# A change to a kernel

A Trainium2 kernel in Tile. Each change is traced through the code before it is run; then its result is given, and at the end why.

## The inputs

From the reference program:

~~~python
D_MODEL = 1024
BATCH = 1
SEQ = 512
DEPTH = 2
D_FF = 2816
MLSTM_HEADS = 4
MLSTM_HEAD_DIM = 64
MLSTM_WIDTH = MLSTM_HEADS * MLSTM_HEAD_DIM
MLSTM_CHUNK = 64
SSM_HEADS = 8
SSM_HEAD_DIM = 64
SSM_WIDTH = SSM_HEADS * SSM_HEAD_DIM
SSM_STATE = 128
SSM_GROUPS = 2
SSM_CONV = 4
SSM_CONV_DIM = SSM_WIDTH + 2 * SSM_GROUPS * SSM_STATE
SSM_CHUNK = 128
DIFF_HEADS = 4
DIFF_QK_DIM = 32
DIFF_V_DIM = 64
DIFF_WIDTH = DIFF_HEADS * DIFF_V_DIM
Q_BLOCK = 128
REL_BUCKETS = 32
REL_MAX_DIST = 128
D_MIX = MLSTM_WIDTH + SSM_WIDTH + DIFF_WIDTH
IN_SPLIT_SIZES = (MLSTM_WIDTH, MLSTM_WIDTH, MLSTM_WIDTH, MLSTM_WIDTH, MLSTM_HEADS, MLSTM_HEADS,
                  SSM_WIDTH, SSM_CONV_DIM, SSM_HEADS,
                  2 * DIFF_HEADS * DIFF_QK_DIM, 2 * DIFF_HEADS * DIFF_QK_DIM, DIFF_WIDTH)
D_IN = sum(IN_SPLIT_SIZES)
NORM_EPS = 1e-6
DEPTH_2 = 1
GRID_W = 64
CTX_LEN = 256
MIX_WIDTH = D_MODEL
DN_WIDTH = MIX_WIDTH // 2
DN_HEADS = 4
DN_HEAD_DIM = DN_WIDTH // DN_HEADS
def setup_inputs(seed=0):
    out = dict(first_inputs(seed))
    for name, value in second_inputs(seed + 1).items():
        if name != "x":
            out[name + "_2"] = value
    return out
def setup_inputs(seed=0):
    import zlib
    import numpy as np
    out = dict(_drawn_inputs(seed))
    spreads = {}
    factors = {'ssm_conv_b': 5.277,
     'ctx_2': 6.973,
     'c_ctx_2': 8.0,
     'b_mod_2': 8.0,
     'norm1_2': 8.0,
     'norm2_2': 8.0,
     'a_log_2': 3.73,
     'dn_norm_2': 8.0,
     'pool_scale_2': 4.297,
     'norm_f_2': 2.827}
    for name, (base, spread) in spreads.items():
        noise = np.random.default_rng([zlib.crc32(name.encode()), seed]).standard_normal(out[name].shape)
        drawn = base * np.exp(spread * noise) if base else spread * noise
        out[name] = __import__('jax').numpy.asarray(drawn.astype(out[name].dtype))
    for name, factor in factors.items():
        out[name] = (out[name] * factor).astype(out[name].dtype)
    return out
~~~

## The kernel

This version passes the check below. Parts that the changes do not touch are left out, as marked.

~~~python
import math
from contextlib import ExitStack
import numpy as np
import concourse.bacc as bacc
import concourse.bass as bass
import concourse.tile as tile
from concourse import mybir
from concourse.bass_utils import run_bass_kernel_spmd
F32 = mybir.dt.float32
F32R = mybir.dt.float32r
I32 = mybir.dt.int32
AF = mybir.ActivationFunctionType
OP = mybir.AluOpType
# ... lines 14 to 16 left out
S = 512
# ... lines 18 to 24 left out
def f32(t):
    return t.bitcast(F32)
def split(g, hi, lo, src):
    g.nc.scalar.copy(hi, src)
    g.nc.vector.tensor_sub(lo, src, f32(hi))
def load_w(g, src, cols, n=128, k=None):
    kt = src.shape[0] // 128
    k = k or kt
    raw = g.wraw.tile([128, 8 * WC], F32, name="wraw")[:, :kt * cols].rearrange("p (k c) -> p k c", c=cols)
    g.nc.sync.dma_start(raw, src.rearrange("(k p) c -> p k c", p=128))
    parts = []
    for k0 in range(0, kt, k):
        for c0 in range(0, cols, n):
            hi = g.wsp.tile([128, 4 * WC], F32R, name="whi")[:, :k * n].rearrange("p (k c) -> p k c", c=n)
# ... lines 39 to 42 left out
def mm3(g, out, lhs, rhs, k_list, pump=None):
# ... lines 44 to 57 left out
    nc.vector.tensor_scalar(i, x.bitcast(I32), 1, None, op0=OP.logical_shift_right)
# ... lines 59 to 69 left out
def row_stats(g, sqs, nt, pool):
# ... lines 71 to 81 left out
    pb = sm(g)
# ... lines 83 to 91 left out
def scaled_x(g, w, more=None):
# ... lines 93 to 96 left out
    sums = []
# ... lines 98 to 109 left out
def ffn(g, norm_w, w_gate, w_up, w_down, side, groups, steps, more=None):
# ... lines 111 to 113 left out
    for nch in groups:
        hs = []
        for c in range(c0, c0 + nch):
            wg = load_w(g, w_gate[:, c * 256:(c + 1) * 256], 256)
            wu = load_w(g, w_up[:, c * 256:(c + 1) * 256], 256)
            for m in range(2):
# ... lines 120 to 125 left out
                pu = fm_proj(g, xh, xl, wu[m])
# ... lines 127 to 145 left out
def bc(ap, shape):
    return ap.to_broadcast(shape)
# ... lines 148 to 181 left out
def fm_proj(g, xh, xl, w, c0=0, ks=range(NK), k0=0, pump=None):
    p = g.ps_m.tile([128, 512], F32, name="mm")
    wh, wl = w
    cs = slice(c0, c0 + 128)
# ... lines 186 to 202 left out
def sm(g):
    return g.ps_s.tile([128, 512], F32, name="sm")
def mixer(g, L, w_in, w_out):
    nc, M = g.nc, g.mix
    V = g.V[L]
    xh, xl, rt, rb = scaled_x(g, V["mix_norm"])
    load_rows(g, L)
    g.scr = lambda: M.tile([128, S + 4], F32, name="scr", bufs=14)
# ... lines 211 to 252 left out
    def scale_qk():
        pt = sm(g)
# ... lines 255 to 259 left out
        for t in (2, 3, 0, 1):
# ... lines 261 to 264 left out
            parts = [g.scr()[:, :S].bitcast(F32R) for _ in range(2)]
# ... lines 266 to 275 left out
    def gates():
# ... lines 277 to 286 left out
        pc = sm(g)
# ... lines 288 to 293 left out
        cs = M.tile([128, 80], F32, name="cs")
# ... lines 295 to 392 left out
def ssd(g, V, fm, G, ys):
# ... lines 394 to 399 left out
    def product(todo):
# ... lines 401 to 403 left out
        py = sm(g)
# ... lines 405 to 416 left out
        if c0 < NT - 1:
# ... lines 418 to 422 left out
            if c0:
                nc.vector.tensor_mul(h8(new), h8(prev), bc(etot[:, c0, :, None], [128, 8, 64]))
                nc.vector.tensor_add(new, new, pst)
            else:
                nc.scalar.copy(new, pst)
            prev = new
    for c in range(NT):
        ts = slice(c * 128, (c + 1) * 128)
        px = sm(g)
        for t in range(4):
            nc.tensor.transpose(px[:, t * 128:(t + 1) * 128], fm[t][:, ts], g.ident)
        xc = h8(g.scr()[:, :S])
        nc.vector.tensor_mul(xc, h8(px), bc(spl[:, c, 0:8][:, :, None], [128, 8, 64]))
        nc.vector.tensor_mul(h8(ysd[c]), h8(px), bc(V["D"][:, :, None], [128, 8, 64]))
        bt = xcd = None
        if c < NT - 1:
            pb = sm(g)
            for q in range(2):
                nc.tensor.transpose(pb[:, q * 128:(q + 1) * 128], fm[4 + q][:, ts], g.ident)
            bt = g.scr()[:, :256].rearrange("p (a b) -> p a b", a=2)
            nc.scalar.copy(bt, pb[:, 0:256].rearrange("p (a b) -> p a b", a=2))
            xcd = h8(g.scr()[:, :S])
            nc.gpsimd.tensor_mul(xcd, xc, bc(dec_in[:, c, :, None], [128, 8, 64]))
# ... lines 446 to 449 left out
        cb = g.scr()[:, :256].rearrange("p (a b) -> p a b", a=2)
        nc.scalar.copy(cb, pcb[:, 0:256].rearrange("p (a b) -> p a b", a=2))
        es = []
        for q in range(2):
            pa = sm(g)
            e = g.scr()[:, :S].rearrange("p (h d) -> p h d", h=4)
            for h in range(4):
                hh = 4 * q + h
                nc.tensor.matmul(pa[:, h * 128:(h + 1) * 128], bc(dtA[:, c, hh:hh + 1], [128, 128]), g.triu,
                                 start=True, stop=True)
                nc.vector.scalar_tensor_tensor(e[:, h, :], pa[:, h * 128:(h + 1) * 128], acs[:, c, hh:hh + 1], g.mneg,
                                               op0=OP.subtract, op1=OP.min)
            nc.scalar.activation(e, e, AF.Exp)
            nc.vector.tensor_mul(e, e, bc(cb[:, q:q + 1, :], [128, 4, 128]))
# ... lines 464 to 472 left out
    while G.get("z") != 2:
        yield
    ssq = M.tile([128, NT, 2], F32, name="ssq")
    sq = g.scr()[:, :256]
# ... lines 477 to 484 left out
    for c in range(NT):
        for q in range(2):
            y = ys[1 + q][:, c, :]
            nc.vector.scalar_tensor_tensor(y, y, srn[:, c, q:q + 1], V["snorm"][:, q * 256:(q + 1) * 256],
# ... lines 489 to 491 left out
def mlstm(g, gt, G, qk, vx, ycat):
# ... lines 493 to 496 left out
    pt = sm(g)
    for i in range(NT):
        nc.tensor.transpose(pt[0:4, i * 128:(i + 1) * 128], a[:, i, :], g.ident)
    aT = g.scr()[0:4, :S]
    nc.vector.tensor_copy(aT, pt[0:4, :])
# ... lines 502 to 505 left out
    for i in range(NT):
        nc.tensor.transpose(pg[:, 4 * i:4 * i + 4], Gr[:, i * 128:(i + 1) * 128], g.ident[0:4, 0:4])
# ... lines 508 to 513 left out
    def product(h, P):
        pn = sm(g)
        for i in range(NT):
            for j in range(i + 1):
                nc.tensor.matmul(pn[:, 66 * i:66 * i + 66], P[j][:, (i - j) * 128:(i - j + 1) * 128], vx[:, j, h, :],
                                 start=(j == 0), stop=(j == i))
        nc.scalar.copy(num[:, h], pn[:, 0:264].rearrange("p (c d) -> p c d", d=66))
        nsq = g.scr()[:, :256].rearrange("p (c d) -> p c d", d=64)
# ... lines 522 to 524 left out
    for h in range(4):
        pr = slice(64 * (h % 2), 64 * (h % 2) + 64)
        pG = sm(g)
        nc.tensor.matmul(pG, bc(g.ident[0:4, h:h + 1], [4, 128]), Gr, start=True, stop=True)
        P = []
        for j in range(NT):
            W = S - 128 * j
            d = g.scr()[:, :W]
            js = slice(j * 128, (j + 1) * 128)
# ... lines 534 to 536 left out
            if W > 128:
                nc.scalar.activation(d[:, 128:], pG[:, 128 * (j + 1):], AF.Exp, scale=-1.0, bias=a[:, j, h:h + 1])
            pq = sm(g)
            nc.tensor.matmul(pq[:, :W], qk[1, h // 2][pr, js], qk[0, h // 2][pr, j * 128:], start=True, stop=True)
            nc.vector.tensor_mul(d, d, pq[:, :W])
# ... lines 542 to 562 left out
    for h in range(4):
        nc.vector.tensor_mul(num[:, h, :, 0:64], num[:, h, :, 0:64], bc(mrn[:, h, :, None], [128, NT, 64]))
        y = ycat[:, :, h * 64:(h + 1) * 64]
        nc.gpsimd.tensor_mul(y, y, num[:, h, :, 0:64])
def attention(g, V, ks, qkd, dv, ycat):
# ... lines 568 to 573 left out
    def load_q(m):
        for r, i in enumerate((0, 0, 1)):
            src = qkd[i, m % 2, :, (m // 2) * 128:(m // 2 + 1) * 128].rearrange("(g p) t -> p g t", p=32)
            nc.sync.dma_start(f32(qt)[32 * r:32 * r + 32, m % 2], src)
# ... lines 578 to 580 left out
    for n in range(len(units) + 3):
        if n >= 3:
# ... lines 583 to 585 left out
            aT = aTs.pop(n - 3)
# ... lines 587 to 589 left out
            if h == 3:
                o = ycat[:, i, :]
                nc.scalar.copy(o, po[:, 0:256])
                sq = g.scr()[:, :256]
                nc.scalar.activation(sq, o, AF.Square)
                nc.vector.reduce_sum(oss[:, i, :], sq.rearrange("p (h d) -> p h d", h=4), axis=AX.X)
        if 2 <= n < len(units) + 2:
            i, h = units[n - 2]
            W = 128 * (i + 1)
            pr = prs.pop(n - 2)
            pT = sm(g)
            for j in range(i + 1):
                nc.tensor.transpose(pT[:, j * 128:(j + 1) * 128], pr[:, j * 128:(j + 1) * 128], g.ident)
            aT = g.scr()[:, :S]
            nc.scalar.copy(aT[:, 0:W], pT[:, 0:W])
            aTs[n - 2] = aT
        if n < len(units):
# ... lines 607 to 609 left out
            W = 128 * (i + 1)
            pr = [g.scr()[:, 0:W] for _ in range(2)]
            mx = M.tile([128, 2], F32, name="amx", bufs=2)
            su = M.tile([128, 2], F32, name="asu", bufs=2)
            for e in range(2):
                p = sm(g)
                nc.tensor.matmul(p[:, :W], qt[0:96, h // 2, 2 * (h % 2) + e], ks[2 * h + e][0:96, 0:W],
                                 start=True, stop=True)
                nc.vector.tensor_tensor_reduce(pr[e], p[:, :W], g.bias[:, h, S - W:], 1.0, -3e38,
# ... lines 619 to 624 left out
            nc.vector.tensor_scalar(pr[1], pr[1], su[:, 1:2], V["nlam"], op0=OP.mult, op1=OP.mult)
# ... lines 626 to 632 left out
    for i in range(NT):
        o = ycat[:, i, :].rearrange("p (h d) -> p h d", h=4)
        nc.vector.tensor_mul(o, o, bc(orn[:, i, :, None], [128, 4, 64]))
        nc.gpsimd.tensor_mul(o, o, bc(V["subln"][:, None, :], [128, 4, 64]))
def modulation(g, I):
    nc, P = g.nc, g.sd
# ... lines 639 to 645 left out
    nc.vector.tensor_add(fold, g.ident[:, 0:32], g.ident[:, 32:64])
    nc.vector.tensor_add(fold, fold, g.ident[:, 64:96])
    nc.vector.tensor_add(fold, fold, g.ident[:, 96:128])
    for b in range(3):
        accs = [P.tile([128, 2048], F32, name=f"macc{i}") for i in range(2 if b == 0 else 1)]
        for k in range(NK):
            w = P.tile([128, 2048], F32, name="mw", bufs=2)
            nc.sync.dma_start(w, I["w_mod"][k * 128:(k + 1) * 128, b * 2048:(b + 1) * 2048])
            for i, acc in enumerate(accs):
# ... lines 655 to 660 left out
        for i, acc in enumerate(accs):
# ... lines 662 to 669 left out
            dst = g.modc if i else g.mod[:, 16 * b:16 * b + 16]
            nc.vector.tensor_add(dst, p[:, 0:16], v["b_mod"][:, 16 * b:16 * b + 16])
def norm_mod(g, xs, n, norm, shift, scale, hi, lo, pool, ring):
    nc = g.nc
    nt = n // 128
# ... lines 675 to 681 left out
    rt, rb = row_stats(g, (acc, sq), nt, pool)
# ... lines 683 to 700 left out
def delta_gates(g, ab, nt, pool, pre):
    nc = g.nc
    def t(n):
        return pool.tile([128, nt, 8], F32, name=pre + n, bufs=1)
    r = {}
    u, la = t("gu"), t("la")
    nc.vector.tensor_add(u, ab[:, :, 0:8], bc(g.V2["dt_bias"][:, None, :], [128, nt, 8]))
    softplus(g, la, u, pool)
    nc.vector.tensor_mul(la, la, bc(g.V2["negA"][:, None, :], [128, nt, 8]))
    nc.vector.tensor_scalar(la, la, -127.0, None, op0=OP.max)
    be = t("be")
    nc.scalar.activation(be, ab[:, :, 8:16], AF.Exp, scale=-1.0)
    nc.vector.tensor_scalar(be, be, 1.0, None, op0=OP.add)
    nc.vector.reciprocal(be, be)
    a, rest = t("a"), t("rest")
# ... lines 716 to 725 stand in the diff
        for d, tri in ((0, g.triu), (1, g.tril)):
            nc.tensor.matmul(pv[:, 0, i, :, 4 * d:4 * d + 4], tri, src[:, :, 4 * d:4 * d + 4], start=True, stop=True)
# ... lines 728 to 733 stand in the diff
    nc.vector.tensor_add(ex[:, 1], sums[:, 0, 0], sums[:, 0, 1])
    nc.vector.tensor_add(ex[:, 2], sums[:, 1, 0], sums[:, 1, 1])
    nc.vector.tensor_sub(ex[:, 3], sums[:, 0, 1], sums[:, 1, 1])
    nc.scalar.activation(ex, ex, AF.Exp)
    r["etot"], r["eg"] = ex[:, 2], ex[:, 0]
    r["neg_eg"], r["beta"], r["nbeta"], r["btail"] = t("neg"), t("bex"), t("nbe"), t("bt")
    nc.vector.tensor_scalar(r["neg_eg"], ex[:, 0], -1.0, None, op0=OP.mult)
# ... lines 741 to 743 left out
    r["tri"], r["id"] = g.tri_r, g.id_r
    return r
def hv(t):
    return t.rearrange("p (h d) -> p h d", h=4)
CS = 8 * (16 * 128 + 16)
def matrices(t):
    return bass.AP(tensor=t.tensor, offset=t.offset, ap=[[128, 128], [CS, 8], [1, 128]])
def prep_keys(g, kraw, nt, P, kt, kf):
    nc = g.nc
    pq = sm(g)
    for h in range(4):
        sq = P["scr"]()[:, :nt * 128]
        nc.scalar.activation(sq, kraw[h], AF.Square)
        for c in range(nt):
            nc.tensor.matmul(pq[:, 4 * c + h:4 * c + h + 1], sq[:, c * 128:(c + 1) * 128], g.ones[:, 0:1],
                             start=True, stop=True)
    st = P["pool"].tile([128, nt, 4], F32, name=P["pre"] + "kst")
    nc.vector.tensor_scalar(st, pq[:, 0:4 * nt].rearrange("p (c h) -> p c h", h=4), 1e-6, None, op0=OP.add)
    rn = P["pool"].tile([128, nt, 4], F32, name=P["pre"] + "krn")
    rsqrt(g, rn, st, P["pool"], P["pre"] + "k")
    yield
    for c in range(nt):
        p = sm(g)
        for h in range(4):
            nc.tensor.transpose(p[:, h * 128:(h + 1) * 128], kraw[h][:, c * 128:(c + 1) * 128], g.ident)
        nc.vector.tensor_mul(hv(kt[c]), hv(p), bc(rn[:, c, :, None], [128, 4, 128]))
        yield
    for c in range(nt):
        p = sm(g)
        for h in range(4):
            nc.tensor.transpose(p[:, h * 128:(h + 1) * 128], kt[c][:, h * 128:(h + 1) * 128], g.ident)
        nc.scalar.copy(kf[c], p)
        yield
def turn_values(g, vraw, nt, vt):
    for c in range(nt):
        p = sm(g)
        for h in range(4):
            g.nc.tensor.transpose(p[:, h * 128:(h + 1) * 128], vraw[h][:, c * 128:(c + 1) * 128], g.ident)
        g.nc.scalar.copy(vt[c], p)
        yield
def delta_round(g, cs, kf, gates, P, out, q=None):
    nc, pool = g.nc, P["pool"]
# ... lines 786 to 809 stand in the diff
        yield
    scr = g.dscr[g.dn % 2]
    g.dn += 1
    nc.sync.dma_start(matrices(scr[0]), Q)
    if q is not None:
        while len(q) < 4:
# ... lines 816 to 826 stand in the diff
    out["b"] = True
    D = pool.tile([64, 16, 16], F32, name="dl_D", bufs=1)
    X = pool.tile([64, 16, 16], F32, name="dl_X", bufs=P["xb"])
    XT = pool.tile([64, 16, 16], F32, name="dl_XT", bufs=P["xb"])
    def blocks(t, m0):
        a = scr[t]
        return bass.AP(tensor=a.tensor, offset=a.offset + m0 * CS, ap=[[CS // 8, 32], [128, 16], [1, 16]])
    nc.sync.dma_start(D[0:32], blocks(0, 0))
    nc.sync.dma_start(XT[32:64], blocks(0, 4))
    nc.vector.tensor_copy(D[32:64], XT[32:64].rearrange("p a b -> p b a"))
    nc.gpsimd.tensor_copy(X.rearrange("p a b -> p (a b)"), g.eye16[0:64, :])
    yield
    for i in range(1, 16):
        t = P["scr"]()[0:64, :256]
        tv = t[:, :i * i].rearrange("p (a b) -> p a b", b=i)
        nc.vector.tensor_mul(tv, X[:, 0:i, 0:i].rearrange("p j c -> p c j"), bc(D[:, 0:i, i][:, None, :], [64, i, i]))
        nc.vector.reduce_sum(X[:, i, 0:i], tv, axis=AX.X)
        if i % 4 == 3:
            yield
    nc.vector.tensor_copy(XT, X.rearrange("p a b -> p b a"))
    for t, m0, src in ((1, 0, X), (2, 4, X), (2, 0, XT), (1, 4, XT)):
        nc.sync.dma_start(blocks(t, m0), src[8 * m0:8 * m0 + 32])
# ... lines 849 to 881 stand in the diff
    U, at = res["u"], res.get("at")
    def four(lhs, rhs):
        p = sm(g)
        for h in range(4):
            hs = slice(h * 128, (h + 1) * 128)
            nc.tensor.matmul(p[:, hs], lhs(h, hs), rhs(h, hs), start=True, stop=True)
        return p
    def scaled(dst, p, col, add):
        for h in range(4):
            hs = slice(h * 128, (h + 1) * 128)
            nc.vector.scalar_tensor_tensor(dst[:, hs], p[:, hs], col(h), add[:, hs], op0=OP.mult, op1=OP.add)
    x, u, ud = {}, {}, {}
    for d, c in enumerate(cs):
        if st[d] is None:
            x[d] = vt[c]
            continue
        x[d] = P["scr"]()[:, :S]
        p = four(lambda h, hs: kf[c][:, hs], lambda h, hs: st[d][:, hs])
        scaled(x[d], p, lambda h: gates["neg_eg"][:, c, 4 * d + h:4 * d + h + 1], vt[c])
    yield
    for d, c in enumerate(cs):
        p = four(lambda h, hs: U[:, 4 * d + h, :], lambda h, hs: x[d][:, hs])
        if not last:
            ud[d] = P["scr"]()[:, :S]
            nc.vector.tensor_mul(hv(ud[d]), hv(p), bc(gates["btail"][:, c, 4 * d:4 * d + 4][:, :, None], [128, 4, 128]))
        if q is not None:
            u[d] = P["scr"]()[:, :S]
            nc.scalar.copy(u[d], p)
    yield
    old = list(st)
    if not last:
        for d, c in enumerate(cs):
            p = four(lambda h, hs: kt[c][:, hs], lambda h, hs: ud[d][:, hs])
            n = P["s"](d)
            if st[d] is None:
                nc.scalar.copy(n, p)
            else:
                scaled(n, st[d], lambda h: gates["etot"][:, c, 4 * d + h:4 * d + h + 1], p)
            st[d] = n
        yield
    if q is not None:
        for d, c in enumerate(cs):
            p = four(lambda h, hs: at[:, 4 * d + h, :], lambda h, hs: u[d][:, hs])
# ... lines 925 to 928 left out
            p = four(lambda h, hs: q[h][:, c * 128:(c + 1) * 128], lambda h, hs: old[d][:, hs])
            scaled(o_acc[c], p, lambda h: gates["eg"][:, c, 4 * d + h:4 * d + h + 1], o_acc[c])
            yield
def delta_ab(g, xh, xl, n, pool, pre, ring):
    nc = g.nc
    nt = n // 128
# ... lines 935 to 938 left out
    nc.scalar.copy(t, p[0:16, :n])
    yield
    p = sm(g)
    for i in range(nt):
        nc.tensor.transpose(p[:, 16 * i:16 * i + 16], t[:, i * 128:(i + 1) * 128], g.ident[0:16, 0:16])
    ab = pool.tile([128, nt, 16], F32, name=pre + "ab")
    nc.vector.tensor_copy(ab, p[:, 0:16 * nt].rearrange("p (c h) -> p c h", h=16))
    return ab
def context(g, I):
    nc, P = g.nc, g.sd
# ... lines 949 to 960 left out
    gates = delta_gates(g, ab, 2, P, "c_")
# ... lines 962 to 971 left out
    kt, kf, vt = [[P.tile([128, S], F32, name="c_" + nm, bufs=2) for _ in range(2)] for nm in ("kt", "kf", "vt")]
    mem = dict(scr=ring, pool=P, pre="c_", xb=1, free=lambda: True)
    yield from prep_keys(g, raw[0:4], 2, mem, kt, kf)
# ... lines 975 to 977 left out
    for r in range(2):
# ... lines 979 to 982 left out
        yield from delta_round(g, (r, 1 - r), kf, gates, mem, res)
        yield from delta_scan(g, (r, 1 - r), st, kt, kf, vt, res, gates, mem)
    g.st = st
def token_mixer(g, I):
    nc, P = g.nc, g.dp
    v = g.V2
    rows = P.tile([128, 128], F32, name="t_rows")
    r0 = I["vecr2"]
    nc.scalar.dma_start(rows, bass.AP(tensor=r0.tensor, offset=r0.offset + 16, ap=[[0, 128], [1, 128]]))
# ... lines 992 to 1003 left out
    mem = dict(scr=ring, pool=P, pre="t_", xb=1)
# ... lines 1005 to 1021 left out
            next(ab)
    except StopIteration as s:
        ab = s.value
    gates = delta_gates(g, ab, NT, P, "t_")
    kt, kf, vt = [[P.tile([128, S], F32, name="t_" + nm, bufs=4) for _ in range(NT)] for nm in ("kt", "kf", "vt")]
    qs = []
    st = list(g.st)
    o_acc = {}
# ... lines 1030 to 1036 stand in the diff
        m = dict(mem, e=lambda: place[0], q=lambda: place[1 + r % 2], t=lambda: place[3], w=lambda: place[4],
                 free=lambda: r == 0 or "u" in res[r - 1])
        yield from delta_round(g, chunks[r], kf, gates, m, res[r], qs)
    def scan(r):
        while "u" not in res[r] or not vt_done:
            yield
        for c in chunks[r]:
            if c not in o_acc:
                o_acc[c] = P.tile([128, S], F32, name="t_raw", bufs=4)
        yield from delta_scan(g, chunks[r], st, kt, kf, vt, res[r], gates, mem, o_acc, qs, first=r < 2,
                              last=r == NT - 1)
    def recurrence():
        rounds, scans = [], [scan(r) for r in range(NT)]
        started = 0
        while scans:
# ... lines 1052 to 1054 left out
            for gens in (rounds, scans):
                for gen in gens[:2 if gens is rounds else 1]:
                    if next(gen, gens) is gens:
# ... lines 1058 to 1060 left out
    side.add(prep_keys(g, raw, NT, mem, kt, kf))
# ... lines 1062 to 1079 left out
    for c in range(2):
        uh, ul = [b4(F32R).rearrange("p (i c) -> p i c", i=NT) for _ in range(2)]
        ps = tok_proj(g, xh, xl, load_w(g, w_in[:, 528 + c * 256:784 + c * 256], 256, 256, 4), 256)
        for i, p in enumerate(ps):
            split(g, uh[:, i, :], ul[:, i, :], p[:, :256])
            side.pump(2)
        for q in (2 * c, 2 * c + 1):
            box = []
            raw_b = g.wraw.tile([128, 8 * WC], F32, name="wraw")[:, :2048].rearrange("p (k c) -> p k c", c=S)
            nc.sync.dma_start(raw_b, I["box"][q].rearrange("(k p) t -> p k t", p=128))
            for h in range(2):
                b = g.wsp.tile([128, 4 * WC], F32R, name="whi")[:, :1024].rearrange("p (k c) -> p k c", c=S)
                nc.scalar.copy(b, raw_b[:, 2 * h:2 * h + 2, :])
                box += [b[:, 0, :], b[:, 1, :]]
            p = g.ps_m.tile([128, 512], F32, name="mm")
            us = slice((q % 2) * 128, (q % 2 + 1) * 128)
# ... lines 1096 to 1103 left out
            pw = P.tile([128, 128], F32, name="t_pw")
# ... lines 1105 to 1110 left out
    for c in range(2):
        ps = tok_proj(g, xh, xl, load_w(g, w_in[:, 16 + c * 256:272 + c * 256], 256, 256, 4), 256)
        for i, p in enumerate(ps):
# ... lines 1114 to 1121 left out
    for c in range(NT):
        sq = ring()
        nc.scalar.activation(sq, o_acc[c], AF.Square)
        nc.vector.reduce_sum(oss[:, c, :], hv(sq), axis=AX.X)
# ... lines 1126 to 1128 left out
    for c in range(NT):
        for h in range(4):
            hs = slice(h * 128, (h + 1) * 128)
            nc.vector.scalar_tensor_tensor(o_acc[c][:, hs], o_acc[c][:, hs], orn[:, c, h:h + 1], rows,
# ... lines 1133 to 1136 left out
    for k in range(4):
        split(g, yh[:, 4 + k, :], yl[:, 4 + k, :], yp[:, k, :])
    for k in range(4):
        p = sm(g)
        for i in range(NT):
            nc.tensor.transpose(p[:, i * 128:(i + 1) * 128], o_acc[i][:, k * 128:(k + 1) * 128], g.ident)
        split(g, yh[:, k, :], yl[:, k, :], p)
# ... lines 1144 to 1158 left out
def route(g, raw, rt, cst, P, aff, place):
    nc = g.nc
    mx = P.tile([128, NT], F32, name="r_mx")
    nc.vector.tensor_mul(aff, raw.rearrange("p (i e) -> p i e", e=16), bc(rt[:, :, None], [128, NT, 16]))
    nc.vector.tensor_add(aff, aff, bc(cst[:, None, :], [128, NT, 16]))
    nc.vector.reduce_max(mx, aff, axis=AX.X)
    nc.vector.tensor_sub(aff, aff, bc(mx[:, :, None], [128, NT, 16]))
# ... lines 1166 to 1168 left out
    nc.vector.tensor_mul(aff, aff, bc(mx[:, :, None], [128, NT, 16]))
    p = sm(g)
    for i in range(NT):
        nc.tensor.transpose(p[0:16, i * 128:(i + 1) * 128], aff[:, i, :], g.ident)
# ... lines 1173 to 1182 left out
    nc.vector.tensor_tensor_scan(pl, bc(g.ones[0:16, 0:1], [16, S]), a, 0.0, op0=OP.mult, op1=OP.add)
# ... lines 1184 to 1186 left out
    for i in range(NT):
        nc.tensor.transpose(p[:, 16 * i:16 * i + 16], pl[:, i * 128:(i + 1) * 128], g.ident[0:16, 0:16])
    nc.vector.tensor_copy(place, p[:, 0:64].rearrange("p (i e) -> p i e", e=16))
    yield
def moe(g, I, P, x_out):
# ... lines 1192 to 1200 left out
    def load():
        n = len(loaded)
        w, b, k = chunks[n]
        src = I["e_" + w][b, k]
        place = n % (NR + 5) - (NR - 2)
        if place < 2 or place >= 5:
            raw = g.wraw.tile([128, 8 * WC], F32, name="wraw")[:, :2 * D] if 0 <= place < 2 else place_of()
            raw = raw.rearrange("p (j c) -> p j c", j=2)
            nc.sync.dma_start(raw, src)
            loaded.append([raw[:, 0], raw[:, 1]])
        else:
            raw = [g.wsp.tile([128, 4 * WC], F32, name=nm)[:, :D] for nm in ("whi", "wlo")]
            for j in range(2):
                nc.sync.dma_start(raw[j], src[:, j])
# ... lines 1215 to 1219 left out
    for k in range(NK):
        nc.tensor.matmul(ps[:, 0:16], bc(shift[:, k:k + 1], [128, 128]), wr[:, k, :], start=(k == 0),
                         stop=(k == NK - 1))
    cst = P.tile([128, 16], F32, name="r_cst")
    nc.scalar.copy(cst, ps[:, 0:16])
    nc.gpsimd.tensor_mul(wr, wr, bc(w[:, :, None], [128, NK, 16]))
    acc, sq = stat_tiles(g)
    pr = sm(g)
    def logits(k):
        for i in range(NT):
            nc.tensor.matmul(pr[:, 16 * i:16 * i + 16], g.x[k][:, i * 128:(i + 1) * 128], wr[:, k, :],
                             start=(k + i == 0), stop=(k == NK - 1 and i == NT - 1), skip_group_check=True)
# ... lines 1232 to 1255 left out
    for q in range(2):
        for i in range(NT):
            p = sm(g)
            for k in range(4):
                nc.tensor.transpose(p[:, k * 128:(k + 1) * 128], xw[4 * q + k][:, i * 128:(i + 1) * 128], g.ident)
            nc.scalar.copy(ht[:, i, q * 512:(q + 1) * 512], p)
# ... lines 1262 to 1266 left out
    pj = [slice(0, 64), slice(64, 128)]
    def gather(b):
        oh = ohs[b] = P.tile([128, NT, 2, 64], F32, name="e_oh")
        for j in range(2):
            e = 2 * b + j
            nc.vector.tensor_tensor(oh[:, :, j, :], bc(place[:, :, e:e + 1], [128, NT, 64]),
                                    bc(g.iota[:, None, :], [128, NT, 64]), op=OP.is_equal)
        xe[b] = P.tile([128, NK, 2, 64], F32, name="e_x", bufs=2)
        yield
        for q in range(2):
# ... lines 1277 to 1284 left out
            (nc.scalar.copy if q else nc.vector.tensor_copy)(
                xe[b][:, 4 * q:4 * q + 4].rearrange("p k j c -> p (k j c)"), p)
    def turn(b):
        oh = ohs[b]
        p = sm(g)
        for i in range(NT):
            nc.tensor.transpose(p[:, i * 128:(i + 1) * 128], oh[:, i].rearrange("p j c -> p (j c)"), g.ident)
        oht[b] = P.tile([128, S], F32R, name="e_oht", bufs=3)
        nc.scalar.copy(oht[b], p)
        pa = sm(g)
        for i in range(NT):
            nc.tensor.matmul(pa[:, 0:2], oh[:, i].rearrange("p j c -> p (j c)"), aff[:, i, 2 * b:2 * b + 2],
                             start=(i == 0), stop=(i == NT - 1))
        for j in range(2):
            nc.vector.tensor_copy(affs[pj[j], b:b + 1], pa[pj[j], j:j + 1])
        yield
    used = [0]
    def product(lhs):
        ps = [g.ps_m.tile([128, 512], F32, name="mm") for _ in range(2)]
        for k in range(NK):
# ... lines 1305 to 1308 left out
            for h in range(2):
                for j in range(2):
                    nc.tensor.matmul(ps[h][pj[j], :], lhs(k, j), raw[j][:, h * 512:(h + 1) * 512], start=(k == 0),
                                     stop=(k == NK - 1), skip_group_check=True)
            side.pump()
        return ps
    def turn_hidden(b, hs):
        yield
        hid[b] = P.tile([128, NK, 2, 64], F32, name="e_hid", bufs=2)
        for q in range(2):
            p = sm(g)
            for k in range(4):
                nc.tensor.transpose(p[:, k * 128:(k + 1) * 128], hs[q][:, k * 128:(k + 1) * 128], g.ident)
            (nc.scalar.copy if q else nc.vector.tensor_copy)(
# ... lines 1323 to 1335 left out
    for b in range(NB + 1):
        if b < NB:
# ... lines 1338 to 1341 left out
            hs = [P.tile([128, 512], F32, name="e_hs", bufs=4) for _ in range(2)]
            for h in range(2):
                th = P.tile([128, S], F32, name="e_full", bufs=2)
                nc.scalar.activation(th, pg[h], AF.Tanh, scale=0.5)
                nc.vector.scalar_tensor_tensor(hs[h], th, 1.0, pg[h], op0=OP.add, op1=OP.mult)
            pu = product(lambda k, j: xe[b][:, k, j, :])
            for h in range(2):
                nc.vector.tensor_mul(hs[h], hs[h], pu[h])
            side.q.insert(0, turn_hidden(b, hs))
# ... lines 1351 to 1378 left out
def t5_bucket(rel):
    n = np.maximum(rel, 0)
    nf = np.maximum(n, 1).astype(np.float32)
    large = 16 + (np.log(nf / np.float32(16)) / np.float32(math.log(8.0)) * np.float32(16)).astype(np.int32)
    return np.where(n < 16, n, np.minimum(large, 31))
def constants():
    p = np.arange(128)
    q = np.arange(128)[None, :]
    pc = p[:, None]
    le = (pc <= q)
    parts = {
        "ident": pc == q,
        "triu": le,
        "tril": pc >= q,
        "mneg": np.where(le, 0.0, -1e30),
        "mnegb": np.where(pc >= q, 0.0, -1e30),
        "mpos": np.where(le, 0.0, 1e30),
        "exch": pc + q == 127,
        "ones": np.ones((128, 128)),
        "blk": (pc // 32) == np.arange(4)[None, :],
        "offd": pc != q,
        "iota": np.broadcast_to(1 + q[:, :64], (128, 64)),
# ... lines 1401 to 1411 stand in the diff
        ends = np.cumsum([parts[n].shape[1] for n in names])
        at.append({n: slice(int(e) - parts[n].shape[1], int(e)) for n, e in zip(names, ends)})
    x = np.arange(640)
    rel = 511 - x
    oneh = np.zeros((33, 640 + 512), np.float32)
    b = t5_bucket(rel)
    oneh[b[rel >= 0], x[rel >= 0]] = 1.0
# ... lines 1419 to 1423 left out
def boxes():
    m, ic = [], []
    def axis(n, w):
        lo = np.clip(np.arange(n) - w // 2, 0, n)
        hi = np.clip(np.arange(n) - w // 2 + w, 0, n)
        f = np.arange(n)[:, None]
        return ((f >= lo) & (f < hi)).astype(np.float32)
    for w in (2, 4, 8, 16):
        b = np.kron(axis(S // 64, w), axis(64, w))
        cnt = b.sum(0)
        m.append(b - np.diag(cnt))
        ic.append(np.float32(1) / cnt)
    return np.stack(m).astype(np.float32), np.stack(ic).astype(np.float32)
def fm(v):
    return np.ascontiguousarray(v.reshape(-1, 128).T)
def host_inputs(a):
    f = {k: np.asarray(v) for k, v in a.items()}
    r = {}
    r["xT"] = np.ascontiguousarray(f["x"][0].T)
# ... lines 1443 to 1452 left out
    r["w_in"] = np.ascontiguousarray(np.concatenate(
# ... lines 1454 to 1456 left out
    for L in range(2):
        vf += [fm(f["ffn1_norm_w"][L]), fm(f["mix_norm_w"][L]), fm(f["ffn2_norm_w"][L])]
        vf += [fm(f["ssm_conv_w"][L, q]) for q in range(4)] + [fm(f["ssm_conv_b"][L])]
        vf += [fm(np.tile(f["diff_q_norm_w"][L].reshape(-1), 2)), fm(np.tile(f["diff_k_norm_w"][L].reshape(-1), 2))]
# ... lines 1461 to 1466 left out
    for n in ("gate", "up", "down"):
        r["e_" + n] = np.ascontiguousarray(f[f"w_{n}_2"][0].reshape(8, 2, NK, 128, D).transpose(0, 2, 3, 1, 4))
    r["vecr2"] = np.concatenate([f["dt_bias_2"][0].reshape(-1), f["a_log_2"][0].reshape(-1), f["dn_norm_2"][0]])
    r["w_mod"] = f["w_mod_2"][0]
    r["ctxT"] = np.ascontiguousarray(f["ctx_2"][0].T)
    w = f["w_in_2"][0]
    r["w_in2"] = np.ascontiguousarray(np.concatenate([w[:, 1536:], w[:, :1536]], 1))
# ... lines 1474 to 1476 left out
    r["vecf"] = np.ascontiguousarray(np.concatenate(vf, 1))
    r["vecr"] = np.ascontiguousarray(np.concatenate(vr))
# ... lines 1479 to 1481 left out
def load_rows(g, L):
# ... lines 1483 to 1490 left out
    v = g.V[L]
# ... lines 1492 to 1509 left out
def setup(g, I, P0):
    nc = g.nc
    C = g.const
    _, at, _ = constants()
    cst = C.tile(list(I["cst"].shape), F32, name="cst")
# ... lines 1515 to 1520 left out
    vecf = C.tile(list(I["vecf"].shape), F32, name="vecf")
# ... lines 1522 to 1527 left out
    g.V = []
    for L in range(2):
# ... lines 1530 to 1536 left out
        g.V.append(v)
    v = dict(norm1=tf(8), norm2=tf(8), b_mod=tf(48), conv_w=tf(48), pool_scale=tf(4), c=tf(16), norm_f=tf(8))
    nc.vector.tensor_scalar(v["conv_w"], v["conv_w"], 0.5, None, op0=OP.mult)
    r2 = C.tile([128, 16], F32, name="row2")
# ... lines 1541 to 1545 left out
    g.mod = C.tile([128, 48], F32, name="mod")
    g.modc = C.tile([128, 16], F32, name="modc")
def spread(g, I):
    nc, P = g.nc, g.sd
# ... lines 1550 to 1560 left out
    scr = g.dram.tile([4, 640], F32, name="bscr")
    nc.sync.dma_start(scr, row)
    g.bias_d = g.dram.tile([4, 128, S], F32, name="biasd")
    for h in range(4):
        m = P.tile([128, S], F32, name="bflip", bufs=2)
        nc.sync.dma_start(m, bass.AP(tensor=scr.tensor, offset=scr.offset + h * 640, ap=[[1, 128], [1, S]]))
# ... lines 1567 to 1569 left out
        nc.scalar.copy(m2, p)
        nc.sync.dma_start(g.bias_d[h], m2)
        yield
    z = P.tile([128, 4, 128], F32, name="bflip", bufs=2)
    nc.gpsimd.memset(z, 0.0)
    g.dscr = []
    g.dn = 0
    for i in range(2):
# ... lines 1578 to 1584 stand in the diff
    _, at, _ = constants()
    cst = C.tile(list(I["cst2"].shape), F32, name="cst2")
# ... lines 1587 to 1600 stand in the diff
    nc = tc.nc
    with ExitStack() as st:
        def pool(name, bufs=1, **k):
            return st.enter_context(tc.tile_pool(name=name, bufs=bufs, **k))
        g.const, g.wraw, g.wsp, g.act = pool("const"), pool("wrawp", 2), pool("wspp", 3), pool("act")
        g.ps_m, g.ps_s = pool("psm", 4, space=PSUM), pool("pss", 4, space=PSUM)
        g.dram = pool("dram", space=bass.MemoryType.DRAM)
# ... lines 1608 to 1612 left out
        def ffn_phase(L, part, side_work=None, groups=(4, 4, 3), steps=1):
            side = Side()
            with ExitStack() as s2:
# ... lines 1616 to 1620 left out
                if side_work is spread:
                    more = [g.sd.tile([128, S], F32, name=f"more{i}") for i in range(2)]
                ffn(g, g.V[L][part + "_norm"], *[I[f"{part}_{w}"][L] for w in ("gate", "up", "down")], side, groups,
# ... lines 1624 to 1633 left out
        setup2(g, I, pool("const2"))
        with tc.tile_pool(name="small2", bufs=1) as g.small:
            ffn_phase(1, "ffn2", context, (3, 3, 3, 2), 2)
        with tc.tile_pool(name="dp", bufs=1) as g.dp:
            y = token_mixer(g, I)
        with tc.tile_pool(name="moe", bufs=1) as P:
            moe(g, I, P, mixer_out(g, I, *y))
# ... lines 1641 to 1647 stand in the diff
    with tile.TileContext(nc) as tc:
        body(tc, I, out)
    if not nc.is_finalized():
        nc.finalize()
    results = run_bass_kernel_spmd(nc, [arrays], core_ids=[0])
    return np.ascontiguousarray(results.results[0]["out"].T)[None]
~~~

## The check

Each version is built for the chip and then run in the instruction-level simulator with its race detector on. The run must end, and the outputs must be finite and agree with the reference within bounds. A version can fail by a data race, a semaphore race, a deadlock, NaN or inf, wrong values, a read of memory that it has not written, or a refusal by the build. The simulator fills memory that was never written with NaN and refuses most reads of bytes that still belong to an earlier tile. Tile gives a tile its slot at its first write; tiles of one tag take their slots in the order in which the code first writes them, while other ready work may be reordered; a deadlock over slots is found when the kernel is built. The race detector takes semaphore waits and drains, with what follows from them, as order. Queue order serves between TensorE's matmuls and transposes, except in the row-tile case below; on another engine it does not order a compute instruction's write after an earlier compute instruction's read, whatever the distance. It also counts as data races, when nothing orders them, two engines on one PSUM bank and 32-partition quadrant, reads included; two matmuls from different row tiles of one tiling mode into one bank and quadrant; and two Pool instructions in which different Q7 cores both read or both write the same 16 partitions, the cores being counted from each operand's start partition. A wait on an engine's compute instruction covers its earlier compute instructions. Most reads of SBUF or PSUM bytes last written under another tensor's name are refused, padding included.

## Change 1, to the kernel above

~~~diff
--- before.py
+++ after.py
@@ -716,10 +716,8 @@
     nc.vector.tensor_scalar(a, la, -786432.0, None, op0=OP.add)
     nc.vector.tensor_scalar(a, a, 786432.0, None, op0=OP.add)
     nc.vector.tensor_sub(rest, la, a)
-    r["parts"] = [pool.tile([128, nt, 8], F32R, name=pre + n, bufs=1) for n in ("pa", "pb", "pc", "pn")]
-    nc.vector.tensor_copy(r["parts"][0], a)
-    split(g, r["parts"][1], r["parts"][2], rest)
-    nc.vector.tensor_scalar(r["parts"][3], a, -1.0, None, op0=OP.mult)
+    r["na"] = pool.tile([128, nt, 8], F32R, name=pre + "pn", bufs=1)
+    nc.vector.tensor_scalar(r["na"], a, -1.0, None, op0=OP.mult)
     p = sm(g)
     pv = p[:, :32 * nt].rearrange("p (s a c h) -> p s a c h", s=2, a=2, h=8)
     for i, src in enumerate((a, rest)):
@@ -728,6 +726,15 @@
         nc.tensor.matmul(pv[:, 1, i], g.ones, src, start=True, stop=True)
     sums = pool.tile([128, 2, 2, nt, 8], F32, name=pre + "sums", bufs=1)
     nc.vector.tensor_copy(sums, pv)
+    parts = pool.tile([128, nt, 4, 8], F32R, name=pre + "parts", bufs=1)
+    for i in range(2):
+        split(g, parts[:, :, 2 * i], parts[:, :, 2 * i + 1], sums[:, 0, i])
+    rows = r["rows"] = pool.tile([128, nt * 128], F32R, name=pre + "rows", bufs=1)
+    nc.gpsimd.memset(f32(rows), 0.0)
+    pt = sm(g)
+    for i in range(nt):
+        nc.tensor.transpose(pt[0:32, i * 128:(i + 1) * 128], f32(parts[:, i]).rearrange("p a b -> p (a b)"), g.ident)
+    nc.scalar.copy(rows[0:32, :], pt[0:32, :nt * 128])
     ex = pool.tile([128, 4, nt, 8], F32, name=pre + "gex", bufs=1)
     nc.vector.tensor_add(ex[:, 0], sums[:, 0, 0], sums[:, 0, 1])
     nc.vector.tensor_sub(sums[:, 0], sums[:, 1], sums[:, 0])
@@ -786,24 +793,35 @@
     e = P["e"]()
     for d, (tri, mask) in enumerate(gates["tri"]):
         p = sm(g)
-        pa, pb, pc, pn = [t[:, cs[d], 4 * d:4 * d + 4] for t in gates["parts"]]
+        pn = gates["na"][:, cs[d], 4 * d:4 * d + 4]
         nc.tensor.matmul(hv(p), tri, bc(pn[:, :, None], [128, 4, 128]), start=True, stop=False, skip_group_check=True)
         nc.tensor.matmul(hv(p), gates["id"], bc(mask[:, None, :], [128, 4, 128]), start=False, stop=False,
                          skip_group_check=True)
         for h in range(4):
-            for t in (pa, pb, pc):
-                nc.tensor.matmul(p[:, h * 128:(h + 1) * 128], bc(t[:, h:h + 1], [128, 128]), tri, start=False,
-                                 stop=t is pc, skip_group_check=True)
+            nc.tensor.matmul(p[:, h * 128:(h + 1) * 128], bc(g.stkd_r[:, 4 * d + h:4 * d + h + 1], [128, 128]),
+                             gates["rows"][:, cs[d] * 128:(cs[d] + 1) * 128], start=False, stop=True,
+                             skip_group_check=True)
         ed = e[:, 4 * d:4 * d + 4, :]
         nc.scalar.activation(ed, hv(p), AF.Exp)
         nc.vector.tensor_mul(ed, ed, bc(gates["nbeta"][:, cs[d], 4 * d:4 * d + 4][:, :, None], [128, 4, 128]))
         yield
     Q = P["q"]()
-    for d in range(2):
+    def inner(name, c, rhs):
+        kept = P.get("kept")
+        if kept is not None and (name, c) in kept:
+            return kept[name, c]
         p = sm(g)
         for h in range(4):
             hs = slice(h * 128, (h + 1) * 128)
-            nc.tensor.matmul(p[:, hs], kf[cs[d]][:, hs], kf[cs[d]][:, hs], start=True, stop=True)
+            nc.tensor.matmul(p[:, hs], kf[c][:, hs], rhs(h, hs), start=True, stop=True)
+        if kept is None:
+            return p
+        t = kept[name, c] = P["keep"]()
+        nc.scalar.copy(t, p)
+        return t
+    for d in range(2):
+        c = cs[d]
+        p = inner("k", c, lambda h, hs: kf[c][:, hs])
         Qd, ed = Q[:, 4 * d:4 * d + 4, :], e[:, 4 * d:4 * d + 4, :]
         nc.vector.tensor_mul(Qd, ed, hv(p))
         nc.gpsimd.tensor_mul(Qd, Qd, bc(g.offd[:, None, :], [128, 4, 128]))
@@ -816,11 +834,8 @@
             yield
         at = P["at"]()
         for d in range(2):
-            p = sm(g)
-            for h in range(4):
-                hs = slice(h * 128, (h + 1) * 128)
-                nc.tensor.matmul(p[:, hs], kf[cs[d]][:, hs], q[h][:, cs[d] * 128:(cs[d] + 1) * 128],
-                                 start=True, stop=True)
+            c = cs[d]
+            p = inner("q", c, lambda h, hs: q[h][:, c * 128:(c + 1) * 128])
             nc.vector.tensor_mul(at[:, 4 * d:4 * d + 4, :], e[:, 4 * d:4 * d + 4, :], hv(p))
             yield
         out["at"] = at
@@ -849,33 +864,49 @@
     yield
     while not P["free"]():
         yield
-    T, U = P["t"](), P["u"]()
-    nc.sync.dma_start(T, matrices(scr[1]))
-    nc.sync.dma_start(U, matrices(scr[2]))
-    yield
-    for lev in range(3):
-        W = P["w"]()
-        for d in range(2):
-            p = sm(g)
-            for h in range(4):
-                m = 4 * d + h
-                nc.tensor.matmul(p[:, h * 128:(h + 1) * 128], Q[:, m, :], T[:, m, :], start=True, stop=True)
-            nc.scalar.copy(W[:, 4 * d:4 * d + 4, :], hv(p))
-        yield
+    halves = [slice(0, 64), slice(64, 128)]
+    T, U, W = P["t"](), P["u"](), P["w"]()[:, :, 0:64]
+    T, V = T[:, :, 0:64], T[:, :, 64:128]
+    for t, dst in ((1, T), (2, V)):
+        for r, hf in enumerate(halves):
+            nc.sync.dma_start(dst[hf], matrices(scr[t])[hf, :, hf])
+    for d in range(2):
+        nc.gpsimd.memset(U[halves[1 - d], 4 * d:4 * d + 4, halves[d]], 0.0)
+    yield
+    def blocks(lhs, rhs):
+        p = sm(g).rearrange("p (m c) -> p m c", m=8)
+        for m in range(8):
+            for hf in halves:
+                nc.tensor.matmul(p[hf, m, :], lhs(hf, m), rhs[hf, m, :], start=True, stop=True, skip_group_check=True)
+        return p
+    for lev in range(2):
+        nc.scalar.copy(W, blocks(lambda hf, m: Q[hf, m, hf], T))
+        yield
+        pu = blocks(lambda hf, m: W[hf, m, :], V)
+        p = blocks(lambda hf, m: V[hf, m, :], W)
         for d in range(2):
             ds = slice(4 * d, 4 * d + 4)
-            pu = sm(g)
-            for h in range(4):
-                m = 4 * d + h
-                nc.tensor.matmul(pu[:, h * 128:(h + 1) * 128], W[:, m, :], U[:, m, :], start=True, stop=True)
-            if lev < 2:
-                p = sm(g)
-                for h in range(4):
-                    m = 4 * d + h
-                    nc.tensor.matmul(p[:, h * 128:(h + 1) * 128], U[:, m, :], W[:, m, :], start=True, stop=True)
-                nc.vector.copy_predicated(T[:, ds, :], bc(g.mrg[:, lev, d, :][:, None, :], [128, 4, 128]), hv(p))
-            nc.vector.copy_predicated(U[:, ds, :], bc(g.mrg[:, lev, 1 - d, :][:, None, :], [128, 4, 128]), hv(pu))
-            yield
+            for dst, src, i in ((T, p, d), (V, pu, 1 - d)):
+                nc.vector.copy_predicated(dst[:, ds, :], bc(g.mrg[:, lev, i, :][:, None, :], [128, 4, 64]), src[:, ds, :])
+        yield
+    p = sm(g)[:, 0:256].rearrange("p (h c) -> p h c", h=4)
+    for h in range(4):
+        for d in range(2):
+            c, a = halves[d], halves[1 - d]
+            nc.tensor.matmul(p[a, h, :], Q[c, 4 * d + h, a], T[c, 4 * d + h, :], start=True, stop=True,
+                             skip_group_check=True)
+    nc.vector.tensor_copy(W[:, 0:4, :], p)
+    for hf, copy in zip(halves, (nc.scalar.copy, nc.gpsimd.tensor_copy)):
+        copy(U[hf, :, hf], V[hf])
+    yield
+    p = sm(g)[:, 0:256].rearrange("p (h c) -> p h c", h=4)
+    for h in range(4):
+        for d in range(2):
+            c, a = halves[d], halves[1 - d]
+            nc.tensor.matmul(p[c, h, :], W[a, h, :], V[a, 4 * d + h, :], start=True, stop=True, skip_group_check=True)
+    for d in range(2):
+        (nc.scalar.copy if d else nc.vector.tensor_copy)(U[halves[d], 4 * d:4 * d + 4, halves[1 - d]], p[halves[d]])
+    yield
     out["u"] = U
 def delta_scan(g, cs, st, kt, kf, vt, res, gates, P, o_acc=None, q=None, first=True, last=False):
     nc = g.nc
@@ -1030,7 +1061,8 @@
     place = [g.xpool.tile([128, 2 * S], F32, name="x").rearrange("p (m d) -> p m d", m=8) for _ in range(5)]
     spare = [[t, s, t] for t, s in zip([P.tile([128, S], F32, name=f"t_s{d}") for d in range(2)], st)]
     mem.update(at=lambda: P.tile([128, 8, 128], F32, name="t_at", bufs=2),
-               u=lambda: P.tile([128, 8, 128], F32, name="t_u", bufs=2), s=lambda d: spare[d].pop())
+               u=lambda: P.tile([128, 8, 128], F32, name="t_u", bufs=2), s=lambda d: spare[d].pop(),
+               kept={}, keep=lambda: P.tile([128, S], F32, name="t_keep", bufs=8))
     res = [{} for _ in range(NT)]
     chunks = [(r, NT - 1 - r) for r in range(NT)]
     def round_(r):
@@ -1401,11 +1433,12 @@
         "eye16": np.broadcast_to(np.eye(16).reshape(1, 256), (128, 256)),
     }
     mrg = []
-    for b in (16, 32, 64):
+    for b in (16, 32):
         low = (pc // (2 * b) == q // (2 * b)) & (pc % (2 * b) >= b) & (q % (2 * b) < b)
-        mrg += [low, low.T]
+        mrg += [np.tile(m[:64, :64], (2, 1)) for m in (low, low.T)]
     parts["mrg"] = np.concatenate(mrg, 1)
-    late = ("tril", "mnegb", "offd", "iota", "eye16", "mrg")
+    parts["stkd"] = (pc < 32) & (pc % 8 == np.arange(8)[None, :])
+    late = ("tril", "mnegb", "offd", "iota", "eye16", "mrg", "stkd")
     cst, at = [], []
     for names in ([n for n in parts if n not in late], late):
         cst.append(np.ascontiguousarray(np.concatenate([parts[n].astype(np.float32) for n in names], 1)))
@@ -1578,7 +1611,7 @@
         ts = [g.dram.tile([1, 8 * CS], F32, name=f"ds{i}{j}") for j in range(3)]
         for t in ts[1:]:
             for m in (0, 4):
-                nc.gpsimd.dma_start(matrices(t)[:, m:m + 4], z)
+                nc.sync.dma_start(matrices(t)[:, m:m + 4], z)
         g.dscr.append(ts)
 def setup2(g, I, C):
     g.w_in2 = I["w_in2"]
@@ -1587,14 +1620,18 @@
     g.nc.scalar.dma_start(cst, I["cst2"])
     for n, sl in at[1].items():
         setattr(g, n, cst[:, sl])
-    g.mrg = g.mrg.bitcast(I32).rearrange("p (l d c) -> p l d c", l=3, d=2)
+    g.mrg = g.mrg.bitcast(I32).rearrange("p (l d c) -> p l d c", l=2, d=2)
     g.s0 = [C.tile([128, S], F32, name=f"s0{d}") for d in range(2)]
     g.wr = C.tile([128, NK, 16], F32, name="wr")
     g.nc.scalar.dma_start(g.wr, I["w_router"].rearrange("(k p) e -> p k e", p=128))
-    r = C.tile([128, 5, 128], F32R, name="cst2r")
-    for i, src in enumerate((g.triu, g.mneg, g.tril, g.mnegb, g.ident)):
-        g.nc.scalar.copy(r[:, i], src)
-    g.tri_r, g.id_r = [(r[:, 0], r[:, 1]), (r[:, 2], r[:, 3])], r[:, 4]
+    r = C.tile([128, 5 * 128 + 8], F32R, name="cst2r")
+    srcs = (g.triu, g.mneg, g.tril, g.mnegb, g.ident)
+    for i, src in enumerate(srcs):
+        g.nc.scalar.copy(r[:, i * 128:(i + 1) * 128], src)
+    g.stkd_r = r[:, 640:648]
+    g.nc.scalar.copy(g.stkd_r, g.stkd)
+    r = [r[:, i * 128:(i + 1) * 128] for i in range(5)]
+    g.tri_r, g.id_r = [(r[0], r[1]), (r[2], r[3])], r[4]
 def body(tc, I, out):
     g = G()
     g.nc, g.tc = tc.nc, tc
@@ -1641,7 +1678,7 @@
             final(g, out, P)
 def kernel(**inputs):
     arrays = host_inputs(inputs)
-    nc = bacc.Bacc("TRN2", target_bir_lowering=False, num_devices=1)
+    nc = bacc.Bacc("TRN2", target_bir_lowering=False, num_devices=1, dynamic_dma_scratch_size=1024)
     I = {k: nc.dram_tensor(k, v.shape, mybir.dt.from_np(v.dtype), kind="ExternalInput").ap()
          for k, v in arrays.items()}
     out = nc.dram_tensor("out", (D, S), F32, kind="ExternalOutput").ap()
~~~

### Trace

1. Hunks in order.
   - `delta_gates`: three of the four `parts` tiles go and `r["na"]` keeps name `pn`. New tiles are `pre + "parts"` [128,nt,4,8] and `pre + "rows"` [128,nt*128] F32R with bufs=1, plus one `sm` bank `pt` for transposes.
   - `delta_round`, decay: three matmuls per head become one, with `g.stkd_r` as lhsT and `gates["rows"]` as rhs.
   - `inner`: key and query products are cached in `t_keep` tiles, bufs=8.
   - Merge: T, V and W are 64 wide, matmuls are 64-row, the zero blocks of U come from a Pool memset, and there are two levels plus a last off-diagonal step.
   - `mem.update` gains `kept` and `keep`.
   - Constants: `mrg` has four 64-column masks, and `stkd` is new.
   - `spread`: the zeroing DMA moves to the sync queue. `setup2`: `cst2r` becomes flat, 648 columns.
   - `kernel`: `dynamic_dma_scratch_size=1024`.

2. Values of the new rows. `pv[:, 0, i]` holds the cumulative sum of `a` (i=0) or `rest` (i=1) over positions. `split` writes high and low into `parts[:, :, 2*i]` and `parts[:, :, 2*i+1]`, so partition 8s+b after the transpose holds part s of column b. For d=1, h=2 the selector column is 6, with ones at partitions 6, 14, 22 and 30: the four parts of column 6. Their sum at position i is the same number that the three removed matmuls gave. `a` is a multiple of 1/16 with magnitude at most 127, so its sum stays under 16256, about 18 bits, which high plus low is expected to hold. `sums[:, 0]` is overwritten by the later `tensor_sub`, but the two splits are traced earlier and Tile keeps that WAR order. Values agree.

3. Are partitions 32 to 127 of `rows` written before the K=128 matmul? `nc.gpsimd.memset(f32(rows), 0.0)` writes all 128 through the same tile, then `nc.scalar.copy(rows[0:32, :], ...)` overwrites 32. No NaN meets the zero selector rows. `pt[0:32, :nt*128]` is fully written by nt transposes.

4. Slot of the new `rows` tile. Calls are `delta_gates(g, ab, 2, P, "c_")` in `context` and `delta_gates(g, ab, NT, P, "t_")` in `token_mixer`. The names become `c_rows` and `t_rows`. Is `t_rows` free? `token_mixer` begins with `rows = P.tile([128, 128], F32, name="t_rows")`, where `P` is `g.dp`, opened by `tc.tile_pool(name="dp", bufs=1)`. The name serves as tag throughout this code (`t_raw`, `wraw` and `scr` are shared across calls by name), and even a tag taken from the variable would be `rows` in both places. So both tiles are in one pool under one tag with one slot, sized to the larger, 2048 bytes.

5. Lifetimes on that slot. First tile: written by `nc.scalar.dma_start(rows, bass.AP(...))` at the top. Last printed read: `nc.vector.scalar_tensor_tensor(o_acc[c][:, hs], o_acc[c][:, hs], orn[:, c, h:h + 1], rows,` in the loop after the recurrence. Second tile: its first write is the Pool memset inside `delta_gates`, which needs the slot, hence the release of the first tile, hence the four-chunk loop of 16 reads. Those reads take `o_acc[c]`, which `delta_scan` writes.

6. Does `o_acc` need the second tile? For round 0, `cs=(0,3)`: the decay matmul reads `gates["rows"][:, 0:128]` and `[:, 384:512]`. That PSUM bank feeds `e`, then `Q`, then U as `res["u"]`, and `at`. `scan` waits for `"u" in res[r]`, and `o_acc[c]` starts from `at` times `u[d]`. So memset waits for the final norm reads, these wait for `o_acc`, `o_acc` waits for the decay matmul, and that waits for the memset. The circle has no member that can run first. Reordering cannot break it, because each link is a data dependence or the single slot, which the tag's tiles take in the order in which the code first writes them.

7. Could a hidden line end the early tile sooner? Lines 992 to 1003 are not shown. The late read still uses `rows` as the operand, loaded from `vecr2` at offset 16, and neither printed tile carries a bufs above 1 for this tag. A rebinding is not visible, and that span is unchanged, written when no collision existed. In `context` the pool and prefix differ (`g.sd`, `c_`), and no printed tile there is called `c_rows`.

8. The cache. `chunks` are (0,3), (1,2), (2,1), (3,0), so `kept` gets four "k" and four "q" entries: eight tiles for bufs=8. Round 2 finds chunks 2 and 1 from round 1. The products have no direction in them, so reuse is sound. In `context`, `P.get("kept")` is None and the PSUM tile is returned.

9. Row tiles in the merge. In `blocks`, row tile 0-63 writes output partitions 0-63 and row tile 64-127 writes 64-127. The Trainium skill's PSUM page ties the collision to one bank and quadrant, and these quadrants differ. In the two last products, d=0 and d=1 swap halves: rows 0-63 write 64-127 and rows 64-127 write 0-63, and then the reverse. Again disjoint. Each product is a single `start=True` matmul, so cleared bits do no harm.

10. Coverage of U. The memsets fill rows 64-127, m 0-3, columns 0-63 and rows 0-63, m 4-7, columns 64-127. The V copies fill both diagonal blocks; the final copies fill rows 0-63, m 0-3, columns 64-127 and rows 64-127, m 4-7, columns 0-63. All 8×128 columns are covered. The Pool copy reads SBUF V, not PSUM, so it is legal. The second `def blocks` shadows the first only after its last DMA use.

11. Space. `dp` grows by 16384 for `t_keep`, 512 for `t_parts` and 1536 for widening the `t_rows` slot from 512, less 384 for three old part tiles: 18048. Constants shrink by 512 columns (2048) and grow by 64. The scratch drops by 15360 if the old size was 16 KiB. Net is about +704 bytes; the total cannot be formed from the printed lines. No Pool-issued DMA remains in the printed lines.

12. Weighing. The cached products, narrowed merge and selector sum hold up. The slot circle of steps 4 to 6 exists on every schedule and would be met at build time, before any simulation. A space refusal is only possible. The forecast is a deadlock over `t_rows`.

Verdict before the run: it deadlocks (chance of passing: 4 in 100).

### Result

The version deadlocked.

~~~text
DeadlockException: Deadlock detected!
Tile t_rows_16840 (needed by I-16841, InstMemset from kernel.py::733) is waiting for a slot of tag 't_rows' (without tag= or offset=, a tile's tag is its name) of pool 'dp' (bufs=1); all of that tag's slots are held by t_rows_16503.
Tile dl_X_17519 (needed by I-17524, InstTensorCopy from kernel.py::852) is waiting for a slot of tag 'dl_X' (without tag= or offset=, a tile's tag is its name) of pool 'dp' (bufs=1); all of that tag's slots are held by dl_X_17287.
Tile t_u_18461 (needed by I-18466, InstMemset from kernel.py::874) is waiting for a slot of tag 't_u' (without tag= or offset=, a tile's tag is its name) of pool 'dp' (bufs=2); all of that tag's slots are held by t_u_17479, t_u_17817.
Tile t_pw_18081 (needed by I-18082, InstDMACopy from kernel.py::1137) is waiting for a slot of tag 't_pw' (without tag= or offset=, a tile's tag is its name) of pool 'dp' (bufs=1); all of that tag's slots are held by t_pw_17992.
Tile sm_17367 (needed by I-17368, InstMatmult from kernel.py::797) is waiting for a slot of tag 'sm' (without tag= or offset=, a tile's tag is its name) of pool 'pss' (bufs=4); all of that tag's slots are held by sm_16842, sm_17127, sm_17136, sm_17346.
Tile whi_18145 (needed by I-18147, InstTensorCopy from kernel.py::28) is waiting for a slot of tag 'whi' (without tag= or offset=, a tile's tag is its name) of pool 'wspp' (bufs=3); all of that tag's slots are held by whi_18064, whi_18066, whi_18141.
Tile wraw_18437 (needed by I-18438, InstDMACopy from kernel.py::1121) is waiting for a slot of tag 'wraw' (without tag= or offset=, a tile's tag is its name) of pool 'wrawp' (bufs=2); all of that tag's slots are held by wraw_18139, wraw_18391.
If the tiles on a line above must be live at the same time, raise bufs= for their tag or give some of them another tag.
  line 1685, in kernel: with tile.TileContext(nc) as tc:
~~~

## Trying a fix

Steps 4 to 6 found this fault: the memset's tile t_rows_16840 waits for the single slot held by t_rows_16503, the norm row of `token_mixer`. The other lines of the message are likely waits behind it. The new tile needs a tag of its own, so only its name changes.

~~~diff
--- before.py
+++ after.py
@@ -730,5 +730,5 @@
     for i in range(2):
         split(g, parts[:, :, 2 * i], parts[:, :, 2 * i + 1], sums[:, 0, i])
-    rows = r["rows"] = pool.tile([128, nt * 128], F32R, name=pre + "rows", bufs=1)
+    rows = r["rows"] = pool.tile([128, nt * 128], F32R, name=pre + "grows", bufs=1)
     nc.gpsimd.memset(f32(rows), 0.0)
     pt = sm(g)
~~~

With tags `t_grows` and `t_rows` the memset no longer waits for the final norm, so the circle is open. Pool `dp` grows by the 512 bytes of the separate norm row, which makes the net of step 11 about 1216 bytes; a space refusal is possible, though slot allocation passed before the deadlock was reported. A second deadlock among `dl_X`, `t_u` or `sm`, or a race in the narrowed merge, may have been hidden. Chance of passing: 66 in 100.

The patched version passed the check.

The pass confirms that the slot circle was the only fault the check meets and that pool `dp` has room for both tiles; the patched version was not run on a chip. The patch cures the fault and gives up no part of the change, only 512 bytes. The try's "slot allocation passed before the deadlock was reported" is false: the message reports tiles still waiting for slots.

## Why change 1 failed

The deciding rule is in the message itself: without `tag=` or `offset=`, a tile's tag is its name. Two tiles of one name in one pool, with `bufs=1` for that tag, therefore take turns, and the second one's first write waits for the last use of the first. Before the change `delta_gates` made no tile ending in `rows`, so the mixer's row had the slot to itself and could stay live across the recurrence.

On a chip. The build stops while the instructions are being ordered, so no program exists and nothing reaches a chip.

The trace in hindsight. The forecast was right. Step 4 decided it by expanding `pre + "rows"` for the caller, and steps 5 and 6 showed that the wait closes on itself.

Step 7 rested on left-out lines 992 to 1003; the result settles it, since the early tile still holds the slot. Step 11 left the space total open under an assumed scratch size. The patched version settles that it fits, with a net of 1216 bytes by that step's count once the two tiles have separate slots. Its pass is also consistent with steps 2, 3, 8, 9 and 10, whose lines it keeps apart from the name, though no run tested them one by one.

To carry over. When a helper that builds names from a prefix gains a tile, expand the name for every caller and compare it with the names already used in that pool. If a one-slot tag is shared, check whether the earlier tile's last read depends on the new tile's data.
